# A change to a kernel

A Trainium2 kernel in raw Bass. Each change is traced through the code before it is run; then its result is given, and at the end why.

## The inputs

From the reference program:

~~~python
D_MODEL = 1024
BATCH = 1
SEQ = 1024
DEPTH = 1
HEAD_DIM = D_MODEL // 16
ATTN_HEADS = 8
ATTN_KV_HEADS = 2
ATTN_GROUP = ATTN_HEADS // ATTN_KV_HEADS
ATTN_WIDTH = ATTN_HEADS * HEAD_DIM
KV_WIDTH = ATTN_KV_HEADS * HEAD_DIM
WINDOW = 128
BLOCK = 128
ROPE_THETA = 10000.0
POOL_WINDOWS = (2, 4, 8, 16)
POOL_GROUPS = 4
POOL_WIDTH = D_MODEL - ATTN_WIDTH
POOL_CH = POOL_WIDTH // POOL_GROUPS
MIX_WIDTH = ATTN_WIDTH + POOL_WIDTH
IN_WIDTH = ATTN_WIDTH + 2 * KV_WIDTH + POOL_WIDTH
PEER_HEADS = 8
PEER_N_KEYS = 128
PEER_N_EXPERTS = PEER_N_KEYS * PEER_N_KEYS
PEER_TOPK = 16
PEER_QDIM = 256
PEER_HALF = PEER_QDIM // 2
PEER_CHUNK = 128
DEEPNORM_ALPHA = (2.0 * DEPTH) ** 0.25
DEEPNORM_BETA = (8.0 * DEPTH) ** -0.25
LN_EPS = 1e-5
kernel_name = "hybrid_swa_sink_pool_peer_deepnorm_adaln"
_drawn_inputs = setup_inputs
def setup_inputs(seed: int = 0) -> dict:
    key = jax.random.key(seed)
    ks = jax.random.split(key, 20)
    def nrm(k, shape, s):
        return jax.random.normal(k, shape, jnp.float32) * s
    col_scale = jnp.concatenate([
        jnp.ones((ATTN_WIDTH + KV_WIDTH,), jnp.float32),
        jnp.full((KV_WIDTH + POOL_WIDTH,), DEEPNORM_BETA, jnp.float32)])
    return {
        "x": nrm(ks[0], (BATCH, SEQ, D_MODEL), 1.0),
        "c": nrm(ks[1], (BATCH, D_MODEL), 1.0),
        "w_ada": nrm(ks[2], (DEPTH, D_MODEL, 6 * D_MODEL), 0.1 * D_MODEL ** -0.5),
        "b_ada": nrm(ks[3], (DEPTH, 6 * D_MODEL), 0.02),
        "w_in": nrm(ks[4], (DEPTH, D_MODEL, IN_WIDTH), D_MODEL ** -0.5) * col_scale,
        "attn_sinks": nrm(ks[5], (DEPTH, ATTN_HEADS), 1.0),
        "w_pool": nrm(ks[6], (DEPTH, POOL_GROUPS, POOL_CH, POOL_CH), POOL_CH ** -0.5),
        "pool_scale": 1.0 + nrm(ks[7], (DEPTH, POOL_WIDTH), 0.02),
        "w_out": nrm(ks[8], (DEPTH, MIX_WIDTH, D_MODEL), DEEPNORM_BETA * MIX_WIDTH ** -0.5),
        "ln1_g": 1.0 + nrm(ks[9], (DEPTH, D_MODEL), 0.02),
        "ln1_b": nrm(ks[10], (DEPTH, D_MODEL), 0.02),
        "w_pq": nrm(ks[11], (DEPTH, D_MODEL, PEER_HEADS * PEER_QDIM), D_MODEL ** -0.5),
        "peer_k1": nrm(ks[12], (DEPTH, PEER_N_KEYS, PEER_HALF), PEER_HALF ** -0.5),
        "peer_k2": nrm(ks[13], (DEPTH, PEER_N_KEYS, PEER_HALF), PEER_HALF ** -0.5),
        "peer_u": nrm(ks[14], (DEPTH, PEER_N_EXPERTS, D_MODEL), D_MODEL ** -0.5),
        "peer_v": nrm(ks[15], (DEPTH, PEER_N_EXPERTS, D_MODEL), DEEPNORM_BETA),
        "ln2_g": 1.0 + nrm(ks[16], (DEPTH, D_MODEL), 0.02),
        "ln2_b": nrm(ks[17], (DEPTH, D_MODEL), 0.02),
    }
def setup_inputs(seed=0):
    import zlib
    import numpy as np
    out = dict(_drawn_inputs(seed))
    spreads = {}
    factors = {'attn_sinks': 8.0, 'pool_scale': 3.447, 'ln2_g': 2.86, 'ln2_b': 2.874}
    for name, (base, spread) in spreads.items():
        noise = np.random.default_rng([zlib.crc32(name.encode()), seed]).standard_normal(out[name].shape)
        drawn = base * np.exp(spread * noise) if base else spread * noise
        out[name] = __import__('jax').numpy.asarray(drawn.astype(out[name].dtype))
    for name, factor in factors.items():
        out[name] = (out[name] * factor).astype(out[name].dtype)
    return out
~~~

## The kernel

This version passes the check below. Parts that the changes do not touch are left out, as marked.

~~~python
from contextlib import ExitStack
import concourse.bass as bass
from concourse import mybir
ALU = mybir.AluOpType
ACT = mybir.ActivationFunctionType
AX = mybir.AxisListType
F32 = mybir.dt.float32
F32R = mybir.dt.float32r
BF16 = mybir.dt.bfloat16
U32 = mybir.dt.uint32
P = 128
D = 1024
DC = D // P
SEQ = 1024
TILES = SEQ // P
HD = 64
HALF = HD // 2
HEADS, KV_HEADS = 8, 2
QW, KVW = HEADS * HD, KV_HEADS * HD
POOLS = (2, 4, 8, 16)
PG = len(POOLS)
PW = D - QW
PEER_HEADS, KEYS, TOPK = 8, 128, 16
NQ = 2 * PEER_HEADS
EXPERTS = KEYS * KEYS
ALPHA = 2.0 ** 0.25
EPS = 1e-5
NEG = -1e30
LOWEST = -3.0e38
NB = 512
RECTS = ((0, 2, 16), (2, 8, 5), (8, 16, 1))
CAND = sum((a1 - a0) * w for a0, a1, w in RECTS)
ROW_START = [sum((min(a, a1) - a0) * w for a0, a1, w in RECTS if a > a0) for a in range(TOPK)]
NTH = TOPK - 1
HALF_T = 64
PIECES = SEQ // HALF_T
C_IDENT = 0
C_IOTA = C_IDENT + P
C_START = C_IOTA + P
C_DSTART = C_START + NTH
C_WIDTH = C_DSTART + NTH
M_MASK = 0
M_BAND = M_MASK + 4 * P
M_COS = M_BAND + PG * 3 * P
M_SIN = M_COS + TILES * HALF
M_WIDTH = M_SIN + TILES * HALF
class Chain:
    def __init__(self, eng, sem):
        self.eng, self.sem, self.n = eng, sem, 0
    def step(self, ins):
        ins.then_inc(self.sem, 1)
        self.n += 1
    def wait(self):
        self.eng.wait_ge(self.sem, self.n)
    def link(self, ins):
        self.step(ins)
        self.wait()
    def clear(self):
        self.wait()
        self.eng.sem_clear(self.sem)
        self.n = 0
def modulation(nc, d, keep):
    CH = 6 * D // NB
    RING = 3
    with ExitStack() as ctx:
        sb = lambda n, s, t=F32: ctx.enter_context(nc.sbuf_tensor(n, s, t))
        sem = lambda n: ctx.enter_context(nc.semaphore(n))
        c_col = sb("c_col", [P, DC])
        c_act = sb("c_act", [P, DC])
        c_rep = sb("c_rep", [P, DC, P])
        ones = sb("ones", [1, P])
        bias = sb("bias", [1, RING, NB])
        wada = sb("wada", [P, RING, DC, NB])
        pool_row = sb("pool_row", [PG, P])
        ps = [ctx.enter_context(nc.psum_tensor(f"ps_mod{i}", [P, NB], F32)) for i in range(2)]
        ps_turn = ctx.enter_context(nc.psum_tensor("ps_turn", [P, PG], F32))
        c_in, const_in, silu_done = sem("c_in"), sem("const_in"), sem("silu_done")
        ones_set, rep_ready = sem("ones_set"), sem("rep_ready")
        w_in = [sem(f"wada_in{i}") for i in range(RING)]
        mod_sum, mod_out = sem("mod_sum"), sem("mod_out")
        gate2_out, turned = sem("gate2_out"), sem("pool_turned")
        pool_ready, rows_in = sem("pool_ready"), sem("ada_rows_in")
        block = ctx.enter_context(nc.Block())
        w_view = d["w_ada"].rearrange("a (p j) n -> (a p) j n", j=DC)
        @block.sync
        def _(sp):
            sp.dma_start(c_col[:, :], d["c"].rearrange("a (p j) -> (a p) j", j=DC)).then_inc(c_in, 16)
            for n in range(CH):
                if n >= RING:
                    sp.wait_ge(mod_sum, n - RING + 1)
# ... lines 91 to 97 stand in the diff
        @block.gpsimd
        def _(pool):
            nc.gpsimd.memset(ones[:, :], 1.0).then_inc(ones_set, 1)
        @block.scalar
        def _(act):
            act.dma_start(keep["const"][:, :], d["const"]).then_inc(const_in, 16)
            act.dma_start(keep["mix_const"][:, :], d["mix_const"]).then_inc(keep["mix_in"], 16)
            act.dma_start(pool_row[:, :], d["pool_scale"].rearrange("a (g p) -> (a g) p", p=P)).then_inc(rows_in, 16)
            act.wait_ge(c_in, 16)
            nc.scalar.activation(c_act[:, :], c_col[:, :], ACT.Silu).then_inc(silu_done, 1)
        @block.tensor
        def _(pe):
            pe.wait_ge(const_in, 16)
            pe.wait_ge(rows_in, 16)
            nc.tensor.transpose(ps_turn[:, 0:PG], pool_row[:, :], keep["const"][0:PG, 0:PG]).then_inc(turned, 1)
            pe.wait_ge(rep_ready, 1)
            pe.wait_ge(ones_set, 1)
            for n in range(CH):
                pe.wait_ge(w_in[n % RING], 32 * (n // RING + 1))
                if n >= 2:
                    pe.wait_ge(mod_out, n - 1)
                for j in range(DC):
                    nc.tensor.matmul(ps[n % 2][:, :], c_rep[:, j, :], wada[:, n % RING, j, :], start=(j == 0), stop=False)
                nc.tensor.matmul(ps[n % 2][:, :], ones[:, :], bias[:, n % RING, :],
                                 start=False, stop=True).then_inc(mod_sum, 1)
        @block.vector
        def _(dve):
            dve.wait_ge(silu_done, 1)
            for j in range(DC):
                last = nc.vector.tensor_copy(c_rep[:, j, :], c_act[:, j:j + 1].to_broadcast([P, P]))
            last.then_inc(rep_ready, 1)
            dve.wait_ge(turned, 1)
            nc.vector.tensor_copy(keep["pool_col"][:, :], ps_turn[:, :]).then_inc(pool_ready, 1)
            for n in range(CH):
                dve.wait_ge(mod_sum, n + 1)
                kind = n * NB // D
# ... lines 134 to 143 stand in the diff
        sem = lambda n: ctx.enter_context(nc.semaphore(n))
        ps = lambda n, w: ctx.enter_context(nc.psum_tensor(n, [P, w], F32))
        const, mix_const, mod, h2T = keep["const"], keep["mix_const"], keep["mod"], keep["h2T"]
        ident = const[:, C_IDENT:C_IDENT + P]
        w_in, w_out = keep["w_in"], keep["w_out"]
        w_pool = sb("w_pool", [P, PG, P])
        ln_g, ln_b = sb("ln1_gain", [P, D]), sb("ln1_bias", [P, D])
        sink = sb("sink", [P, HEADS])
        xt, xr = sb("x_tile", [P, D]), sb("x_residual", [P, D])
        h, hT = sb("h_tile", [P, D]), sb("hT", [P, DC, P])
        rot_a, rot_b = sb("rot_a", [P, 10 * HD]), sb("rot_b", [P, 10 * HD])
        qk = sb("qk", [P, 10 * HD])
        qT, kT = sb("qT", [P, 4, P]), sb("kT", [P, 2, P])
        v, pin = sb("v", [P, 2, KVW]), sb("pool_in", [P, 2, PW])
        s = sb("scores", [P, 2, 4, 2 * P])
        pT = sb("probsT", [P, 8, P])
        small = sb("small", [P, 5, HEADS])
        pooledT = rot_a[:, 0:PW]
        mixT = sb("mixT", [P, DC, P])
        y, h2 = sb("y", [P, D]), sb("h2", [P, D])
        stats, mv, rstd = sb("stats", [P, 2, 6]), sb("mean_var", [P, 2]), sb("rstd", [P, 2])
        power = sb("power", [P, 1])
        ps_t, ps_p, ps_s, ps_o = ps("ps_t", 2 * NB), ps("ps_p", 3 * NB), ps("ps_s", 2 * NB), ps("ps_o", NB)
        w_ready, x_in, xr_in, x1_out = sem("mix_rows_in"), sem("x_in"), sem("xr_in"), sem("x1_out")
        zeroed = sem("zeroed")
        h_ready, h_turned, hT_ready, proj_done = sem("h_ready"), sem("h_turned"), sem("hT_ready"), sem("proj_done")
        rope_done, qk_turned, qkT_ready, vp_ready = sem("rope_done"), sem("qk_turned"), sem("qkT_ready"), sem("vp_ready")
        scores_done, s_ready, negm_ready, exp_done = sem("scores_done"), sem("s_ready"), sem("negm_ready"), sem("exp_done")
        rden_ready, probs_ready, pT_done, pT_ready = sem("rden_ready"), sem("probs_ready"), sem("pT_done"), sem("pT_ready")
        pv_done, mixa_ready, pooled_done, pooledT_ready = sem("pv_done"), sem("mixa_ready"), sem("pooled_done"), sem("pooledT_ready")
        y_done, mixb_ready, out_done, out_taken, res_done = (
            sem("y_done"), sem("mixb_ready"), sem("out_done"), sem("out_taken"), sem("res_done"))
        var_ready, rstd_ready, x1_ready, h2_ready = sem("var_ready"), sem("rstd_ready"), sem("x1_ready"), sem("h2_ready")
        h2_turned, h2T_ready = sem("h2_turned"), sem("h2T_ready")
        dve_chain, pool_chain = sem("dve_chain1"), sem("pool_chain1")
        block = ctx.enter_context(nc.Block())
        x_view = d["x"].rearrange("a (t p) n -> (a t) p n", p=P)
        def over_tiles(eng, body):
            body(0)
            body(1)
            with eng.Fori(2, TILES - 1) as i:
                body(i)
            body(TILES - 1)
        first = lambda i: isinstance(i, int) and i == 0
        final_tile = lambda i: isinstance(i, int) and i == TILES - 1
        @block.sync
        def _(sp):
            sp.dma_start(xt[:, :], x_view[0]).then_inc(x_in, 16)
            def store_x1(i):
# ... lines 193 to 204 stand in the diff
            store_x1(TILES - 1)
            sp.wait_ge(x1_out, 16 * TILES)
        @block.gpsimd
        def _(pool):
            nc.gpsimd.memset(kT[:, 0, :], 0.0).then_inc(zeroed, 1)
            nc.gpsimd.memset(v[:, 0, :], 0.0).then_inc(zeroed, 1)
            nc.gpsimd.memset(pin[:, 0, :], 0.0).then_inc(zeroed, 1)
            nc.gpsimd.memset(power[:, :], -0.5).then_inc(zeroed, 1)
            chain = Chain(pool, pool_chain)
            def make_h(i):
                pool.wait_ge(x_in, 16 * i + 16)
                if at_least(i, 1):
                    pool.wait_ge(h_turned, i)
                chain.link(nc.gpsimd.tensor_tensor(h[:, :], xt[:, :], mod[:, 1, :], ALU.mult))
                nc.gpsimd.tensor_tensor(h[:, :], h[:, :], mod[:, 0, :], ALU.add).then_inc(h_ready, 1)
                chain.clear()
            def make_h2(i):
                pool.wait_ge(var_ready, i + 1)
                nc.gpsimd.tensor_tensor(rstd[:, 0:1], rstd[:, 1:2], power[:, :], ALU.pow).then_inc(rstd_ready, 1)
                if at_least(i, 1):
                    pool.wait_ge(h2_turned, i)
                pool.wait_ge(x1_ready, i + 1)
                chain.link(nc.gpsimd.tensor_tensor(h2[:, :], y[:, :], mod[:, 4, :], ALU.mult))
                nc.gpsimd.tensor_tensor(h2[:, :], h2[:, :], mod[:, 3, :], ALU.add).then_inc(h2_ready, 1)
                chain.clear()
            def body(i):
                if not final_tile(i):
                    make_h(i + 1)
                if not first(i):
                    make_h2(i - 1)
            make_h(0)
            over_tiles(pool, body)
            make_h2(TILES - 1)
        @block.scalar
        def _(act):
            for dst, name in ((ln_g, "ln1_g"), (ln_b, "ln1_b")):
                act.dma_start(dst[:, :], d[name].to_broadcast([P, D])).then_inc(w_ready, 16)
            act.dma_start(sink[:, :], d["attn_sinks"].to_broadcast([P, HEADS])).then_inc(w_ready, 16)
            act.dma_start(w_pool[:, :, :], d["w_pool"].rearrange("a g p n -> (a p) g n")).then_inc(w_ready, 16)
            def take_hT(i):
                act.wait_ge(h_turned, i + 1)
                nc.scalar.activation(hT[:, :, :], ps_t[:, :].rearrange("p (j t) -> p j t", t=P), ACT.Copy).then_inc(hT_ready, 1)
            def take_values(i):
                act.wait_ge(proj_done, i + 1)
                nc.scalar.activation(pin[:, 1, :], ps_p[:, 2 * NB:3 * NB], ACT.Copy)
                act.wait_ge(rope_done, i + 1)
                nc.scalar.activation(v[:, 1, :], ps_p[:, QW + KVW:QW + 2 * KVW], ACT.Copy).then_inc(vp_ready, 1)
            def take_h2T(i):
                act.wait_ge(h2_turned, i + 1)
                nc.scalar.activation(h2T[:, :, bass.ds(i * P, P)], ps_t[:, :].rearrange("p (j t) -> p j t", t=P), ACT.Copy).then_inc(h2T_ready, 1)
            def body(i):
# ... lines 256 to 261 stand in the diff
                    act.wait_ge(negm_ready, 2 * i + r + 1)
                    for n in range(4):
                        hd = 4 * r + n
                        nc.scalar.activation(s[:, r, n, :], s[:, r, n, :], ACT.Exp, bias=small[:, 1, hd:hd + 1],
                                             accum_out=small[:, 2, hd:hd + 1])
                    last = nc.scalar.activation(small[:, 3, 4 * r:4 * r + 4], small[:, 3, 4 * r:4 * r + 4], ACT.Exp)
                    last.then_inc(exp_done, 1)
                for r in range(2):
                    act.wait_ge(exp_done, 2 * i + r + 1)
                    act.wait_ge(rden_ready, 2 * i + r + 1)
                    for n in range(4):
                        hd = 4 * r + n
# ... lines 274 to 287 stand in the diff
                    nc.scalar.activation(pin[:, 0, :], pin[:, 1, :], ACT.Copy).then_inc(moved, 1)
                    act.wait_ge(moved, i + 1)
                    take_values(i + 1)
            moved = ctx.enter_context(nc.semaphore("block_moved"))
            take_hT(0)
            take_values(0)
            over_tiles(act, body)
            take_h2T(TILES - 1)
# ... lines 296 to 310 stand in the diff
                for at, src, width in ((0, 0, QW), (QW, QW, 2 * KVW), (2 * NB, QW + 2 * KVW, PW)):
                    for j in range(DC):
                        last = nc.tensor.matmul(ps_p[:, at:at + width], hT[:, j, :], w_in[:, j, src:src + width],
                                                start=(j == 0), stop=(j == DC - 1))
                last.then_inc(proj_done, 1)
            def turn_h2(i):
                pe.wait_ge(h2_ready, i + 1)
                for j in range(DC):
                    last = nc.tensor.transpose(ps_t[:, j * P:(j + 1) * P], h2[:, j * P:(j + 1) * P], ident)
                last.then_inc(h2_turned, 1)
            def body(i):
                pe.wait_ge(rope_done, i + 1)
# ... lines 323 to 329 stand in the diff
                pe.wait_ge(vp_ready, i + 1)
                for g in range(PG):
                    own = M_BAND + (3 * g + (0 if first(i) else 1)) * P
                    prev = M_BAND + (3 * g + 2) * P
                    out = ps_o[:, g * P:(g + 1) * P]
                    nc.tensor.matmul(out, pin[:, 1, g * P:(g + 1) * P], mix_const[:, own:own + P], start=True, stop=False)
# ... lines 336 to 341 stand in the diff
                    for n in range(4):
                        last = nc.tensor.matmul(ps_s[:, n * 2 * P:(n + 1) * 2 * P], qT[HD * r:HD * r + HD, n, :],
                                                kT[HD * r:HD * r + HD, :, :], start=True, stop=True)
                    last.then_inc(scores_done, 1)
                score_round(0)
                pe.wait_ge(pooledT_ready, i + 1)
                for g in range(PG):
                    last = nc.tensor.matmul(ps_o[:, g * P:(g + 1) * P], w_pool[:, g, :],
                                            pooledT[:, g * P:(g + 1) * P], start=True, stop=True)
                last.then_inc(y_done, 1)
                pe.wait_ge(s_ready, 2 * i + 1)
# ... lines 353 to 369 stand in the diff
                        for k in range(2):
# ... lines 371 to 376 stand in the diff
                for half in range(2):
                    for j in range(DC):
# ... lines 379 to 384 stand in the diff
        @block.vector
        def _(dve):
# ... lines 387 to 393 stand in the diff
                cos = mix_const[:, bass.ds(i * HALF + M_COS, HALF)]
                sin = mix_const[:, bass.ds(i * HALF + M_SIN, HALF)]
                ra = rot_a[:, :].rearrange("p (n a c) -> p n a c", a=2, c=HALF)
                rb = rot_b[:, :].rearrange("p (n a c) -> p n a c", a=2, c=HALF)
                qk4 = qk[:, :].rearrange("p (n a c) -> p n a c", a=2, c=HALF)
                for a in range(2):
                    V.tensor_tensor(ra[:, :, a, :], src[:, :, a, :], cos.unsqueeze(1).to_broadcast([P, 10, HALF]), ALU.mult)
                    last = V.tensor_tensor(rb[:, :, a, :], src[:, :, 1 - a, :], sin.unsqueeze(1).to_broadcast([P, 10, HALF]), ALU.mult)
                chain.link(last)
                for a, op in ((0, ALU.subtract), (1, ALU.add)):
                    by_pair = lambda t: t[:, 0:HEADS, a, :].rearrange("p (g j) c -> p g j c", g=2)
                    V.tensor_tensor(qk4[:, 0:HEADS, a, :].rearrange("p (j g) c -> p g j c", g=2), by_pair(ra), by_pair(rb), op)
                    last = V.tensor_tensor(qk4[:, HEADS:, a, :], ra[:, HEADS:, a, :], rb[:, HEADS:, a, :], op)
                last.then_inc(rope_done, 1)
            def scores_and_max(i, r):
                hs = slice(4 * r, 4 * r + 4)
                dve.wait_ge(scores_done, 2 * i + r + 1)
                mask = mix_const[:, M_MASK:M_MASK + 2 * P] if first(i) else mix_const[:, M_MASK + 2 * P:M_MASK + 4 * P]
                V.scalar_tensor_tensor(s[:, r, :, :], ps_s[:, :].rearrange("p (n k) -> p n k", n=4), HD ** -0.5,
                                       mask.unsqueeze(1).to_broadcast([P, 4, 2 * P]), ALU.mult, ALU.add).then_inc(s_ready, 1)
                dve.wait_ge(s_ready, 2 * i + r + 1)
                chain.link(V.tensor_reduce(small[:, 0, hs], s[:, r, :, :], AX.X, ALU.max))
                chain.link(V.tensor_tensor(small[:, 0, hs], small[:, 0, hs], sink[:, hs], ALU.max))
                V.tensor_tensor(small[:, 3, hs], sink[:, hs], small[:, 0, hs], ALU.subtract)
                V.tensor_scalar(small[:, 1, hs], small[:, 0, hs], -1.0, None, ALU.mult).then_inc(negm_ready, 1)
            def denominators(i, r):
                hs = slice(4 * r, 4 * r + 4)
                dve.wait_ge(exp_done, 2 * i + r + 1)
                chain.link(V.tensor_tensor(small[:, 0, hs], small[:, 2, hs], small[:, 3, hs], ALU.add))
                V.reciprocal(small[:, 4, hs], small[:, 0, hs]).then_inc(rden_ready, 1)
            def norm_stats(i):
                dve.wait_ge(res_done, i + 1)
                V.bn_stats(stats[:, 0, :], y[:, 0:NB])
                chain.link(V.bn_stats(stats[:, 1, :], y[:, NB:D]))
                chain.link(V.bn_aggr(mv[:, :], stats[:, :, :]))
                V.tensor_scalar_add(rstd[:, 1:2], mv[:, 1:2], EPS).then_inc(var_ready, 1)
                chain.step(V.scalar_tensor_tensor(y[:, :], y[:, :], mv[:, 0:1], ln_g[:, :], ALU.subtract, ALU.mult))
            def norm_apply(i):
                chain.wait()
                dve.wait_ge(rstd_ready, i + 1)
                V.scalar_tensor_tensor(y[:, :], y[:, :], rstd[:, 0:1], ln_b[:, :], ALU.mult, ALU.add).then_inc(x1_ready, 1)
            def residual(i):
                dve.wait_ge(out_done, i + 1)
                if at_least(i, 1):
                    dve.wait_ge(x1_out, 16 * i)
                V.tensor_tensor(y[:, :], ps_s[:, :], mod[:, 2, :], ALU.mult).then_inc(out_taken, 1)
                dve.wait_ge(out_taken, i + 1)
                dve.wait_ge(xr_in, 16 * i + 16)
# ... lines 442 to 449 stand in the diff
                                keep["pool_col"][:, :].unsqueeze(2).to_broadcast([P, PG, P]), ALU.mult).then_inc(mixb_ready, 1)
                if not first(i):
                    norm_stats(i - 1)
                denominators(i, 0)
                denominators(i, 1)
                if not first(i):
                    norm_apply(i - 1)
                if not final_tile(i):
                    rope(i + 1)
                residual(i)
                chain.clear()
            rope(0)
            over_tiles(dve, body)
            norm_stats(TILES - 1)
            norm_apply(TILES - 1)
def in_pairs(eng, count, body, straight=1):
    for n in range(2 * straight):
        body(n, n % 2)
    with eng.Fori(straight, count // 2 - 1) as m:
        body(2 * m, 0)
        body(2 * m + 1, 1)
    body(count - 2, 0)
    body(count - 1, 1)
def at_least(n, k):
    return not isinstance(n, int) or n >= k
def one(view, n):
    if isinstance(n, int):
        return view[:, n]
    return view[:, bass.ds(n, 1)].rearrange("p m j n -> p (m j) n")
def queries(nc, d, keep):
    with ExitStack() as ctx:
        sb = lambda n, s, t=F32: ctx.enter_context(nc.sbuf_tensor(n, s, t))
        sem = lambda n: ctx.enter_context(nc.semaphore(n))
        ps = lambda n, w: ctx.enter_context(nc.psum_tensor(n, [P, w], F32))
        const, h2T, h_part = keep["const"], keep["h2T"], (keep["h_hi"], keep["h_lo"])
        ident = const[:, C_IDENT:C_IDENT + P]
        k_rows, keysT = sb("key_rows", [P, 2, P]), sb("keysT", [P, 2, P])
        w_raw = sb("wq_raw", [P, 2, DC, P])
        w_part = (sb("wq_hi", [P, 2, DC, P], F32R), sb("wq_lo", [P, 2, DC, P], F32R))
        qT = sb("queriesT", [P, 2, SEQ])
        score = sb("score_rows", [P, 2, TILES, P])
        ps_q = [ps(f"ps_q{e}", 2 * NB) for e in range(2)]
        ps_s = [ps(f"ps_s{e}", 2 * NB) for e in range(2)]
        keys_in, keys_turned, keysT_ready = sem("keys_in"), sem("keys_turned"), sem("keysT_ready")
        hi_ready, lo_ready = sem("h2_hi_ready"), sem("h2_lo_ready")
        w_in = [sem(f"wq_in{e}") for e in range(2)]
        whi_ready, wlo_ready = sem("wq_hi_ready"), sem("wq_lo_ready")
        q_done, qT_ready, s_done, s_ready = sem("q_done"), sem("qT_ready"), sem("s_done"), sem("s_rows_ready")
        stored = [sem(f"scores_stored{e}") for e in range(2)]
        block = ctx.enter_context(nc.Block())
        w_view = d["w_pq"].rearrange("a (j p) (m n) -> (a p) m j n", p=P, n=P)
        s_view = d["scores_keep"].rearrange("t p (m k) -> p m t k", k=KEYS)
        @block.sync
        def _(sp):
            sp.dma_start(k_rows[:, 0, :], d["peer_k1"].rearrange("a k c -> (a k) c")).then_inc(keys_in, 16)
            sp.dma_start(k_rows[:, 1, :], d["peer_k2"].rearrange("a k c -> (a k) c")).then_inc(keys_in, 16)
            def body(n, e):
                if at_least(n, 2):
                    sp.wait_ge(wlo_ready, n - 1)
                sp.dma_start(w_raw[:, e, :, :], one(w_view, n)).then_inc(w_in[e], 16)
            in_pairs(sp, NQ, body)
        @block.gpsimd
        def _(pool):
            def body(n, e):
                pool.wait_ge(s_ready, n + 1)
                pool.wait_ge(keys_in, 32)
                pool.dma_start(one(s_view, n), score[:, e, :, :]).then_inc(stored[e], 16)
            in_pairs(pool, NQ, body)
            for e in range(2):
                pool.wait_ge(stored[e], 16 * PEER_HEADS)
        @block.scalar
        def _(act):
            def w_hi(n, e):
                act.wait_ge(w_in[e], 8 * (n - e) + 16)
                if at_least(n, 2):
                    act.wait_ge(q_done, n - 1)
                nc.scalar.activation(w_part[0][:, e, :, :], w_raw[:, e, :, :], ACT.Copy).then_inc(whi_ready, 1)
            def body(n, e):
                if not isinstance(n, int) or n < NQ - 1:
                    w_hi(n + 1, 1 - e)
                act.wait_ge(q_done, n + 1)
                if at_least(n, 2):
                    act.wait_ge(s_done, n - 1)
                nc.scalar.activation(qT[:, e, :], ps_q[e][:, :], ACT.Copy).then_inc(qT_ready, 1)
            act.wait_ge(keys_turned, 1)
            nc.scalar.activation(keysT[:, :, :], ps_s[0][:, 0:2 * P].rearrange("p (a k) -> p a k", a=2), ACT.Copy).then_inc(keysT_ready, 1)
            w_hi(0, 0)
            for j in range(DC):
                nc.scalar.activation(h_part[0][:, j, :], h2T[:, j, :], ACT.Copy).then_inc(hi_ready, 1)
            in_pairs(act, NQ, body)
        @block.tensor
        def _(pe):
# ... lines 542 to 546 left out
            def key_scores(n, e):
                pe.wait_ge(qT_ready, n + 1)
                if at_least(n, 2):
# ... lines 550 to 553 left out
            def body(n, e):
# ... lines 555 to 558 left out
                if at_least(n, 2):
                    pe.wait_ge(qT_ready, n - 1)
                for half in range(2):
                    k = 0
                    for a, b in ((0, 0), (1, 0), (0, 1)):
                        if fresh and half == 0 and a == 1:
                            pe.wait_ge(wlo_ready, 1)
                        for j in range(DC):
                            if fresh and half == 0 and (a, b) != (1, 0):
                                pe.wait_ge(hi_ready if b == 0 else lo_ready, j + 1)
                            last = nc.tensor.matmul(ps_q[e][:, half * NB:(half + 1) * NB], w_part[a][:, e, j, :],
                                                    h_part[b][:, j, half * NB:(half + 1) * NB], start=(k == 0), stop=(k == 3 * DC - 1))
# ... lines 571 to 577 left out
        def _(dve):
            V = nc.vector
            def w_lo(n, e):
                dve.wait_ge(whi_ready, n + 1)
                if at_least(n, 2):
                    dve.wait_ge(q_done, n - 1)
                V.tensor_tensor(w_part[1][:, e, :, :], w_raw[:, e, :, :], w_part[0][:, e, :, :].bitcast(F32), ALU.subtract).then_inc(wlo_ready, 1)
            def rows_out(n, e):
                dve.wait_ge(s_done, n + 1)
                if at_least(n, 2):
                    dve.wait_ge(stored[e], 8 * (n - e))
                V.tensor_copy(score[:, e, :, :], ps_s[e][:, :].rearrange("p (t k) -> p t k", k=P)).then_inc(s_ready, 1)
            def body(n, e):
                if not isinstance(n, int) or n < NQ - 1:
                    w_lo(n + 1, 1 - e)
                if at_least(n, 1):
                    rows_out(n - 1, 1 - e)
            w_lo(0, 0)
            for j in range(DC):
# ... lines 597 to 600 left out
def routing(nc, d, keep):
# ... lines 602 to 606 left out
    with ExitStack() as ctx:
        sb = lambda n, s, t=F32: ctx.enter_context(nc.sbuf_tensor(n, s, t))
        sem = lambda n: ctx.enter_context(nc.semaphore(n))
        ps = lambda n, w: ctx.enter_context(nc.psum_tensor(n, [P, w], F32))
        const, h_part = keep["const"], (keep["h_hi"], keep["h_lo"])
# ... lines 612 to 614 left out
        gates = [keep["h2T"][:, :, :].rearrange("p j n -> p (j n)").rearrange("p (k t) -> p k t", t=HALF_T),
# ... lines 616 to 641 left out
        same = sb("same_key", [P, 2, UNIT, P], BF16)
        u_raw = sb("u_raw", [P, 2, D])
        uT = (sb("uT_hi", [P, 2, DC, P], F32R), sb("uT_lo", [P, 2, DC, P], F32R))
        hid = sb("hid", [P, 2, SEQ])
        ps_u, ps_g = ps("ps_u", 2 * NB), ps("ps_gate", 2 * NB)
        ps_h = [ps(f"ps_h{e}", 2 * NB) for e in range(2)]
# ... lines 648 to 703 left out
        def _(pool):
            def load_scores(i):
                pool.dma_start(sc[:, :, :].rearrange("p n k -> p (n k)"), d["scores_keep"][i]).then_inc(scores_in, 16)
            def gate_unit(tile, unit):
                slot = unit % 2
                n = tile * UNITS + unit
                if at_least(n, 2):
# ... lines 711 to 727 left out
        def _(act):
            def u_hi(e, step, fresh=False):
                act.wait_ge(u_turned, step + 1)
                nc.scalar.activation(uT[0][:, e, :, :], ps_u[:, :].rearrange("p (j k) -> p j k", k=P), ACT.Copy).then_inc(uhi_ready, 1)
            def lo_rows(tile, unit):
                slot = unit % 2
                act.wait_ge(same_ready, tile * UNITS + unit + 1)
                for t in range(UNIT):
                    tok = slice(unit * UNIT + t, unit * UNIT + t + 1)
                    last = nc.scalar.activation(hot2[:, slot, t, 1, :], same[:, slot, t, :], ACT.Copy, scale=gate_part[1][:, tok])
                last.then_inc(lo_hot_ready, 1)
            def pair(i, c, step0, tile, units, unit0):
# ... lines 740 to 742 left out
                for e in range(2):
# ... lines 744 to 752 left out
                    if at_least(step, 2):
# ... lines 754 to 767 left out
            def take_routes(i):
                act.wait_ge(route_turned, i + 1)
                nc.scalar.activation(routeT[:, :, :], ps_g[:, 0:3 * P].rearrange("p (n t) -> p n t", t=P), ACT.Copy).then_inc(routeT_ready, 1)
# ... lines 771 to 774 left out
        def _(pe):
            def turn(e, step):
                pe.wait_ge(u_in[e], 8 * (step - e) + 16)
                if at_least(step, 1):
                    pe.wait_ge(ulo_ready, step)
                for j in range(DC):
                    last = nc.tensor.transpose(ps_u[:, j * P:(j + 1) * P], u_raw[:, e, j * P:(j + 1) * P], ident)
                last.then_inc(u_turned, 1)
            def hidden(e, step, quarter):
                half = quarter // 2
                if quarter == 0:
                    pe.wait_ge(ulo_ready, step + 1)
                    if at_least(step, 2):
                        pe.wait_ge(gelu_done, step - 1)
                products = [(a, b, j) for a, b in ((0, 0), (0, 1), (1, 0)) for j in range(DC)]
                for n in range(quarter % 2 * len(products) // 2, (quarter % 2 + 1) * len(products) // 2):
                    a, b, j = products[n]
                    last = nc.tensor.matmul(ps_h[e][:, half * NB:(half + 1) * NB], uT[a][:, e, j, :],
                                            h_part[b][:, j, half * NB:(half + 1) * NB],
# ... lines 794 to 796 left out
            def gate_unit(tile, unit):
# ... lines 798 to 801 left out
                for t in range(UNIT):
                    if t % (UNIT // FILLS) == 0 and at_least(n, 1):
# ... lines 804 to 821 left out
            def turn_routes(i):
                pe.wait_ge(route_ready, i + 1)
                if at_least(i, 1):
# ... lines 825 to 832 left out
        def _(dve):
# ... lines 834 to 941 left out
            def hot_rows(tile, unit):
# ... lines 943 to 945 left out
                if at_least(n, 2):
# ... lines 947 to 954 left out
            def take_gates(tile, unit):
                half, n = unit // (UNITS // 2), tile * UNITS + unit
                if unit % (UNITS // 2) == 0 and at_least(tile, 1):
                    dve.wait_ge(stored[half], 16 * tile)
                for f in range(FILLS):
                    dve.wait_ge(gate_done, FILLS * n + f + 1)
                    at = (unit * UNIT + f * UNIT // FILLS) % HALF_T
                    sums = ps_g[:, f * NB:(f + 1) * NB].rearrange("p (t a k) -> p k t a", a=2, k=KEYS)
# ... lines 963 to 997 left out
def outputs(nc, d, keep):
    G4 = 4
    GROUPS = KEYS // G4
    with ExitStack() as ctx:
        sb = lambda n, s, t=F32: ctx.enter_context(nc.sbuf_tensor(n, s, t))
        sem = lambda n: ctx.enter_context(nc.semaphore(n))
        ps = lambda n, w: ctx.enter_context(nc.psum_tensor(n, [P, w], F32))
        acc = keep["acc"]
# ... lines 1006 to 1010 left out
        ps_a = [ps(f"ps_a{e}", 2 * NB) for e in range(2)]
        ps_y = [ps(f"ps_y{b}", NB) for b in range(4)]
# ... lines 1013 to 1036 left out
        def _(sp):
            def body(g, slot):
                for e in range(G4):
                    step, raw, pr = G4 * g + e, e % 2, e // 2
                    if at_least(step, 2):
                        sp.wait_ge(gated, step - 1)
                    sp.dma_start(hid[:, raw, :], one2(hid_view, step)).then_inc(h_in[raw], 16)
                    if e % 2 == 0:
                        if at_least(g, 1):
# ... lines 1046 to 1048 left out
                    if at_least(step, 2):
# ... lines 1050 to 1084 left out
        def _(act):
            def body(g, slot):
                for e in range(G4):
                    step, raw = G4 * g + e, e % 2
                    act.wait_ge(v_in[raw], 16 * (2 * g + e // 2) + 16)
                    if at_least(g, 2) and e == 0:
                        act.wait_ge(y_done, (g - 1) * YP)
                    nc.scalar.activation(v_part[0][:, slot, e, :], v_raw[:, raw, :], ACT.Copy).then_inc(vhi_ready, 1)
                    act.wait_ge(gated, step + 1)
                    nc.scalar.activation(a_part[0][:, slot, e, :], ps_a[raw][:, :], ACT.Copy).then_inc(ahi_ready, 1)
            in_pairs(act, GROUPS, body)
            act.wait_ge(alo_ready, KEYS)
            for n in range(TILES + 1):
                if n < TILES:
# ... lines 1099 to 1101 left out
                    nc.scalar.activation(ps_a[n % 2][:, :], x1_rows[n // 2][:, n % 2, :], ACT.Copy, scale=ALPHA).then_inc(x1_scaled, 1)
                if n:
# ... lines 1104 to 1106 left out
                    nc.scalar.activation(acc[:, t, :], acc[:, t, :], ACT.Copy, scale=rstd[:, t, 0:1]).then_inc(scaled, 1)
        @block.tensor
        def _(pe):
            def body(g, slot):
                pe.wait_ge(alo_ready, G4 * g + G4)
                pe.wait_ge(vlo_ready, G4 * g + G4)
                for t in range(TILES):
                    if t >= 2 or at_least(g, 1):
                        pe.wait_ge(y_added, g * YP + 2 * t - 2)
                    for half in range(2):
                        n = 0
                        for e in range(G4):
                            for a, b in ((0, 0), (0, 1), (1, 0)):
                                last = nc.tensor.matmul(ps_y[(2 * t + half) % 4][:, :], a_part[a][:, slot, e, t * P:(t + 1) * P],
                                                        v_part[b][:, slot, e, half * NB:(half + 1) * NB],
# ... lines 1122 to 1126 left out
        def _(dve):
            V = nc.vector
            def add_out(g, q):
                t, half = q // 2, q % 2
                dve.wait_ge(y_done, g * YP + q + 1)
                if q == 0 and at_least(g, 1):
                    dve.wait_ge(y_added, g * YP)
                dst = acc[:, t, half * NB:(half + 1) * NB]
                if at_least(g, 1):
# ... lines 1136 to 1138 left out
            def body(g, slot):
                for e in range(G4):
# ... lines 1141 to 1143 left out
                    if at_least(step, 2):
# ... lines 1145 to 1147 left out
                    for q in range(BESIDE[e], BESIDE[e + 1]):
                        if at_least(g, 1):
# ... lines 1150 to 1152 left out
                for q in range(BESIDE[G4], YP):
                    if at_least(g, 1):
                        add_out(g - 1, q)
            chain = Chain(dve, dve_chain)
            def norm(t):
# ... lines 1158 to 1161 left out
                V.bn_stats(stats[:, t, 0, :], z[:, 0:NB])
                chain.link(V.bn_stats(stats[:, t, 1, :], z[:, NB:D]))
# ... lines 1164 to 1179 left out
def build(nc, d):
# ... lines 1181 to 1185 left out
    keep = {}
    with ExitStack() as ctx:
        sb = lambda n, s, t=F32: ctx.enter_context(nc.sbuf_tensor(n, s, t))
        keep["h2T"] = keep["acc"] = sb("h2T_then_sums", [P, DC, SEQ])
        with nc.sbuf_tensor("const", [P, C_WIDTH], F32) as const:
            keep["const"] = const
            with ExitStack() as mix:
                msb = lambda n, s: mix.enter_context(nc.sbuf_tensor(n, s, F32))
                keep["mod"], keep["pool_col"] = msb("mod", [P, 6, D]), msb("pool_col", [P, PG])
                keep["w_in"], keep["w_out"] = msb("w_in", [P, DC, QW + 2 * KVW + PW]), msb("w_out", [P, DC, D])
                keep["mix_const"] = msb("mix_const", [P, M_WIDTH])
                keep["mix_in"] = mix.enter_context(nc.semaphore("mix_weights_in"))
                modulation(nc, d, keep)
                mixing(nc, d, keep)
            with nc.sbuf_tensor("h_hi", [P, DC, SEQ], F32R) as h_hi, nc.sbuf_tensor("h_lo", [P, DC, SEQ], F32R) as h_lo:
                keep["h_hi"], keep["h_lo"] = h_hi, h_lo
                queries(nc, d, keep)
                routing(nc, d, keep)
        outputs(nc, d, keep)
_INS = ['x', 'c', 'w_ada', 'b_ada', 'w_in', 'attn_sinks', 'w_pool', 'pool_scale', 'w_out', 'ln1_g', 'ln1_b',
        'w_pq', 'peer_k1', 'peer_k2', 'peer_u', 'peer_v', 'ln2_g', 'ln2_b']
def shape_constants():
# ... lines 1208 to 1216 left out
    for g, w in enumerate(POOLS):
        own = (s <= t) & (t - s < w)
        prev = t + P - s < w
        first = np.where(own, 1.0 / np.minimum(t + 1, w), 0.0) - (s == t)
        for n, band_of in enumerate((first, own / w - (s == t), prev / w)):
# ... lines 1222 to 1251 left out
~~~

## The check

Each version is built for the chip and then run in the instruction-level simulator with its race detector on. The run must end, and the outputs must be finite and agree with the reference within bounds. A version can fail by a data race, a semaphore race, a deadlock, NaN or inf, wrong values, a read of memory that it has not written, or a refusal by the build. The simulator fills memory that was never written with NaN and refuses most reads of bytes that still belong to an earlier tile. The race detector takes semaphore waits and drains, with what follows from them, as order. Queue order serves between TensorE's matmuls and transposes, except in the row-tile case below; on another engine it does not order a compute instruction's write after an earlier compute instruction's read, whatever the distance. It also counts as data races, when nothing orders them, two engines on one PSUM bank and 32-partition quadrant, reads included; two matmuls from different row tiles of one tiling mode into one bank and quadrant; and two Pool instructions in which different Q7 cores both read or both write the same 16 partitions, the cores being counted from each operand's start partition. A wait on an engine's compute instruction covers its earlier compute instructions. Most reads of SBUF or PSUM bytes last written under another tensor's name are refused, padding included.

## Change 1, to the kernel above

~~~diff
--- before.py
+++ after.py
@@ -91,7 +91,9 @@
                 sp.dma_start(wada[:, n % RING, :, :],
                              w_view[:, :, n * NB:(n + 1) * NB]).then_inc(w_in[n % RING], 16)
                 sp.dma_start(bias[:, n % RING, :], d["b_ada"][:, n * NB:(n + 1) * NB]).then_inc(w_in[n % RING], 16)
-            load_mix_weights(sp, d, keep)
+                if CH - DC <= n + 1 < CH:
+                    load_mix_weights(sp, d, keep, n + 1 - (CH - DC))
+            load_mix_weights(sp, d, keep, DC - 1)
             sp.wait_ge(mod_out, CH)
             sp.dma_start(d["gate2_keep"], keep["mod"][:, 5, :]).then_inc(gate2_out, 16)
             sp.wait_ge(gate2_out, 16)
@@ -134,10 +136,9 @@
                 one = 0.0 if kind in (0, 3) else 1.0
                 at = (n * NB) % D
                 nc.vector.tensor_scalar_add(keep["mod"][:, kind, at:at + NB], ps[n % 2][:, :], one).then_inc(mod_out, 1)
-def load_mix_weights(sp, d, keep):
-    ready = keep["mix_in"]
-    sp.dma_start(keep["w_in"][:, :, :], d["w_in"].rearrange("a (j p) n -> (a p) j n", p=P)).then_inc(ready, 16)
-    sp.dma_start(keep["w_out"][:, :, :], d["w_out"].rearrange("a (j p) n -> (a p) j n", p=P)).then_inc(ready, 16)
+def load_mix_weights(sp, d, keep, j):
+    for name in ("w_in", "w_out"):
+        sp.dma_start(keep[name][:, j, :], d[name].rearrange("a (j p) n -> (a p) j n", p=P)[:, j, :]).then_inc(keep["mix_in"], 16)
 def mixing(nc, d, keep):
     with ExitStack() as ctx:
         sb = lambda n, s, t=F32: ctx.enter_context(nc.sbuf_tensor(n, s, t))
@@ -193,12 +194,12 @@
                 sp.wait_ge(x1_ready, i + 1)
                 sp.dma_start(d["x1_keep"][i], y[:, :]).then_inc(x1_out, 16)
             def body(i):
+                if not final_tile(i):
+                    sp.wait_ge(h_ready, i + 1)
+                    sp.dma_start(xt[:, :], x_view[i + 1]).then_inc(x_in, 16)
                 if not first(i):
                     sp.wait_ge(res_done, i)
                 sp.dma_start(xr[:, :], x_view[i]).then_inc(xr_in, 16)
-                if not final_tile(i):
-                    sp.wait_ge(h_ready, i + 1)
-                    sp.dma_start(xt[:, :], x_view[i + 1]).then_inc(x_in, 16)
                 if not first(i):
                     store_x1(i - 1)
             over_tiles(sp, body)
@@ -256,6 +257,8 @@
                 act.wait_ge(qk_turned, i + 1)
                 nc.scalar.activation(qT[:, :, :], ps_t[:, 0:4 * P].rearrange("p (j t) -> p j t", t=P), ACT.Copy)
                 nc.scalar.activation(kT[:, 1, :], ps_t[:, 4 * P:5 * P], ACT.Copy).then_inc(qkT_ready, 1)
+                act.wait_ge(pooled_done, i + 1)
+                nc.scalar.activation(pooledT[:, :], ps_o[:, :], ACT.Copy).then_inc(pooledT_ready, 1)
                 if not final_tile(i):
                     take_hT(i + 1)
                 for r in range(2):
@@ -274,14 +277,17 @@
                         last = nc.scalar.activation(s[:, r, n, :], s[:, r, n, :], ACT.Copy, scale=small[:, 4, hd:hd + 1])
                     last.then_inc(probs_ready, 1)
                 for r in range(2):
-                    act.wait_ge(pT_done, 2 * i + r + 1)
-                    if r or not first(i):
-                        act.wait_ge(pv_done, 2 * i + r)
-                    nc.scalar.activation(pT[:, :, :], ps_t[:, :].rearrange("p (j t) -> p j t", t=P), ACT.Copy).then_inc(pT_ready, 1)
+                    for f in range(2):
+                        n = 4 * i + 2 * r + f
+                        act.wait_ge(pT_done, n + 1)
+                        if r or not first(i):
+                            act.wait_ge(pv_done, n - 1)
+                        nc.scalar.activation(pT[:, 4 * f:4 * f + 4, :], ps_t[:, f * NB:(f + 1) * NB].rearrange("p (j t) -> p j t", t=P),
+                                             ACT.Copy).then_inc(pT_ready, 1)
+                act.wait_ge(pv_done, 4 * i + 4)
+                nc.scalar.activation(mixT[:, 0:4, :], ps_o[:, :].rearrange("p (j t) -> p j t", t=P), ACT.Copy).then_inc(mixa_ready, 1)
                 if not first(i):
                     take_h2T(i - 1)
-                act.wait_ge(pv_done, 2 * i + 2)
-                nc.scalar.activation(mixT[:, 0:4, :], ps_o[:, :].rearrange("p (j t) -> p j t", t=P), ACT.Copy).then_inc(mixa_ready, 1)
                 if not final_tile(i):
                     nc.scalar.activation(kT[:, 0, :], kT[:, 1, :], ACT.Copy)
                     nc.scalar.activation(v[:, 0, :], v[:, 1, :], ACT.Copy)
@@ -296,15 +302,16 @@
         @block.tensor
         def _(pe):
             pe.wait_ge(zeroed, 4)
-            pe.wait_ge(keep["mix_in"], 48)
+            pe.wait_ge(keep["mix_in"], 16 * (1 + 2 * DC))
             pe.wait_ge(w_ready, 64)
-            def project(i):
+            def turn_h(i):
                 pe.wait_ge(h_ready, i + 1)
                 if at_least(i, 1):
                     pe.wait_ge(qkT_ready, i)
                 for j in range(DC):
                     last = nc.tensor.transpose(ps_t[:, j * P:(j + 1) * P], h[:, j * P:(j + 1) * P], ident)
                 last.then_inc(h_turned, 1)
+            def project(i):
                 if at_least(i, 1):
                     pe.wait_ge(vp_ready, i)
                 pe.wait_ge(hT_ready, i + 1)
@@ -323,7 +330,7 @@
                 if at_least(i, 2):
                     pe.wait_ge(h2T_ready, i - 1)
                 elif i == 1:
-                    pe.wait_ge(pT_ready, 2)
+                    pe.wait_ge(pT_ready, 4)
                 for j in range(4):
                     nc.tensor.transpose(ps_t[:, j * P:(j + 1) * P], qk[:, j * P:(j + 1) * P], ident)
                 nc.tensor.transpose(ps_t[:, 4 * P:5 * P], qk[:, QW:QW + KVW], ident).then_inc(qk_turned, 1)
@@ -336,6 +343,8 @@
                     last = nc.tensor.matmul(out, pin[:, 0, g * P:(g + 1) * P], mix_const[:, prev:prev + P], start=False, stop=True)
                 last.then_inc(pooled_done, 1)
                 pe.wait_ge(qkT_ready, i + 1)
+                if not final_tile(i):
+                    turn_h(i + 1)
                 if not first(i):
                     pe.wait_ge(out_taken, i)
                 def score_round(r):
@@ -353,17 +362,15 @@
                 score_round(1)
                 if not final_tile(i):
                     project(i + 1)
-                for r in range(2):
-                    pe.wait_ge(probs_ready, 2 * i + r + 1)
-                    if r:
-                        pe.wait_ge(pT_ready, 2 * i + 1)
-                    for n in range(8):
+                def turn_probs(r, f):
+                    if f == 0:
+                        pe.wait_ge(probs_ready, 2 * i + r + 1)
+                    for n in range(4 * f, 4 * f + 4):
                         last = nc.tensor.transpose(ps_t[:, n * P:(n + 1) * P], s[:, r, n // 2, (n % 2) * P:(n % 2 + 1) * P], ident)
                     last.then_inc(pT_done, 1)
-                    if r == 0:
-                        pe.wait_ge(mixb_ready, i + 1)
-                    pe.wait_ge(pT_ready, 2 * i + r + 1)
-                    for n in range(4):
+                def mix_values(r, f):
+                    pe.wait_ge(pT_ready, 4 * i + 2 * r + f + 1)
+                    for n in range(2 * f, 2 * f + 2):
                         hd = 4 * r + n
                         at = HD * (hd % 2)
                         out = ps_o[at:at + HD, (hd // 2) * P:(hd // 2 + 1) * P]
@@ -371,6 +378,15 @@
                             last = nc.tensor.matmul(out, v[:, k, r * HD:(r + 1) * HD], pT[:, 2 * n + k, :],
                                                     start=(k == 0), stop=(k == 1))
                     last.then_inc(pv_done, 1)
+                turn_probs(0, 0)
+                turn_probs(0, 1)
+                pe.wait_ge(mixb_ready, i + 1)
+                mix_values(0, 0)
+                turn_probs(1, 0)
+                mix_values(0, 1)
+                turn_probs(1, 1)
+                mix_values(1, 0)
+                mix_values(1, 1)
                 if not first(i):
                     turn_h2(i - 1)
                 pe.wait_ge(mixa_ready, i + 1)
@@ -379,6 +395,7 @@
                         last = nc.tensor.matmul(ps_s[:, half * NB:(half + 1) * NB], mixT[:, j, :],
                                                 w_out[:, j, half * NB:(half + 1) * NB], start=(j == 0), stop=(j == DC - 1))
                 last.then_inc(out_done, 1)
+            turn_h(0)
             project(0)
             over_tiles(pe, body)
             turn_h2(TILES - 1)
@@ -387,7 +404,7 @@
             chain = Chain(dve, dve_chain)
             V = nc.vector
             dve.wait_ge(w_ready, 64)
-            dve.wait_ge(keep["mix_in"], 48)
+            dve.wait_ge(keep["mix_in"], 16 * (1 + 2 * DC))
             def rope(i):
                 dve.wait_ge(proj_done, i + 1)
                 src = ps_p[:, 0:10 * HD].rearrange("p (n a c) -> p n a c", a=2, c=HALF)
@@ -442,8 +459,6 @@
                 V.scalar_tensor_tensor(y[:, :], xr[:, :], ALPHA, y[:, :], ALU.mult, ALU.add).then_inc(res_done, 1)
             def body(i):
                 scores_and_max(i, 0)
-                dve.wait_ge(pooled_done, i + 1)
-                V.tensor_copy(pooledT[:, :], ps_o[:, :]).then_inc(pooledT_ready, 1)
                 scores_and_max(i, 1)
                 dve.wait_ge(y_done, i + 1)
                 V.tensor_tensor(mixT[:, 4:8, :], ps_o[:, :].rearrange("p (g t) -> p g t", g=PG),
~~~

### Trace

1. The hunks, in order.
 a. `modulation`, SP: `load_mix_weights` goes from one call to a call per row block inside the `n` loop, plus one call with `DC - 1` behind the loop.
 b. `load_mix_weights(sp, d, keep, j)`: two DMAs, into `w_in[:, j, :]` and `w_out[:, j, :]`, each adding 16 to `mix_in`.
 c. `mixing`, SP: the `xt` load moves in front of the `xr` load.
 d. ACT: `pooledT` copy from `ps_o` arrives here from DVE.
 e. ACT: `pT` is taken in halves of 4 blocks; `pT_ready` now rises by 4 a tile; the `mixT[:, 0:4]` copy moves in front of `take_h2T`.
 f. PE and DVE: the `mix_in` wait goes from 48 to `16 * (1 + 2 * DC)`.
 g. PE: `turn_h` is split from `project` and placed after `qkT_ready`; the tile 1 wait becomes `pT_ready` 4.
 h. PE: probability turns and value products in halves; `pT_done` and `pv_done` rise by 4 a tile.
 i. DVE: the `pooledT` copy is removed.

2. Hunk a, by hand. `CH = 6 * D // NB` = 6144 / 512 = 12 and `DC` = 8, so `CH - DC` = 4. The condition `CH - DC <= n + 1 < CH` is 4 <= n+1 < 12, so n = 3 to 10. The argument is `n + 1 - (CH - DC)`. First trip n = 3: j = 0. Middle n = 6: j = 3. n = 9: j = 6. n = 10: n+1 = 11 < 12, j = 7. n = 11: n+1 = 12, no call. The loop therefore issues j = 0 to 7, all eight blocks. Then `load_mix_weights(sp, d, keep, DC - 1)` issues j = 7 once more.

3. Question: does anything order the second write of block 7 after the first? First: n = 10 issues the DMAs into `w_in[:, 7, :]` and `w_out[:, 7, :]`. After that SP runs n = 11: `sp.wait_ge(mod_sum, n - RING + 1)` with value 9, two DMAs into slot 2, then the second block 7 pair. `mod_sum` 9 is PE's chunk 8, which waited only on `w_in[2]` (the wada semaphore) for chunks 2, 5 and 8. Those DMAs were issued before the block 7 pair and signal another semaphore. No instruction in `modulation` waits on `mix_in` in the printed code; the wait on SP between the pairs covers nothing of it. The two pairs are on one SP queue, but the Trainium skill's DMA page says completion there is not FIFO, and that only the full completion semaphore tells that data has landed. So two writes of the same SBUF bytes, `w_in[:, 7, :]` (1280 columns of fp32 per partition), are unordered. Equal source data does not order them. This is a write-write data race, met inside `modulation`.

4. Hunk f against the count. Increments to `mix_in`: `mix_const` gives 16, nine calls of two DMAs give 288, in all 304. The waits ask for 16 * 17 = 272. In the passing code 16 + 32 = 48 matched all increments. Now PE and DVE can pass 272 with two DMAs' worth of increments outstanding, and which ones is open. PE's reads of `w_in[:, j, src:src + width]` in `project` can thus meet the second write of block 7, or even an unlanded other block. That is a second data race, and also a wait that different increments can meet. The DMA page warns that DMAs sharing one semaphore can fill each other's count. Both come after the race of step 3 in program time.

5. Shapes of b: `keep["w_in"][:, j, :]` is [128, 1280], and the source `rearrange(...)[:, j, :]` is [128, 1280]; `w_out` likewise with 1024. Dim 0 carries the partitions. Legal.

6. Hunk c. `xt` reload for i+1 waits `h_ready` i+1, which POOL raises in `make_h(i)` after both tensor ops. `xr` reload still waits `res_done` i. POOL's `make_h(1)` in body 0 needs `x_in` 32, issued after `h_ready` 1. The move makes no cycle, since `h_ready` does not hang on `xr` of tile i.

7. Hunks d and i. `pooledT` is `rot_a[:, 0:PW]`. DVE's last reads of `rot_a` are in `rope(i)`; PE's body starts with `pe.wait_ge(rope_done, i + 1)` and then raises `pooled_done`, which ACT waits for. DVE overwrites `rot_a` in `rope(i + 1)`, after `dve.wait_ge(y_done, i + 1)`, and the y matmuls waited `pooledT_ready`. Bank of `ps_o`: PE writes y only after that wait. This closes.

8. Hunk g. `turn_h(i + 1)` writes both banks of `ps_t` behind `pe.wait_ge(qkT_ready, i + 1)`, so ACT's reads of qT and kT are finished. ACT's `take_hT(i + 1)` overwrites `hT` after `h_turned` i+2, an increment issued on PE behind all `project(i)` matmuls. `project(i + 1)` waits `hT_ready` i+2 before `turn_probs` rewrites `ps_t`. For cycles: ACT stands at `pooled_done` i+1 before `take_hT`; PE raises it before `turn_h`, after `vp_ready` i+1, which ACT raised in the preceding body. Tile 0 uses `turn_h(0)`, `project(0)`. Closed.

9. Hunks e and h, tile 0: ACT n = 0 waits `pT_done` 1, n = 1 waits 2; PE turns (0,0) into bank 0 and (0,1) into bank 1, so ACT reading bank 0 beside PE's bank 1 does not collide. n = 2 waits `pT_done` 3 and `pv_done` 1; PE issues `mix_values(0, 0)` before `turn_probs(1, 0)`. Half f of `pT` was last read by product n-2, whose count is n-1: the wait is exact. `turn_probs(1, 0)` rewrites bank 0 after `pT_ready` 1, `turn_probs(1, 1)` rewrites bank 1 after `pT_ready` 2. Middle tile i = 3: n = 12 waits `pv_done` 11, already reached when PE ended tile 2. Last tile i = 7: final `pv_done` is 32 = 4 * 7 + 4. `turn_h2(i - 1)` comes after `pT_ready` 4i+4.

10. Order of mixT and h2T: ACT copies `ps_o` after `pv_done` 4i+4, then takes `h2_turned`. PE turns h2 before waiting `mixa_ready`, and ACT needs nothing from PE past `pv_done`. The tile 1 wait of `pT_ready` 4 equals tile 0's total. No deadlock.

11. Weighing. The reordered tile loop holds. The fault lies in the weight loading: block 7 is sent twice with no wait between, certain on every schedule, and it comes first. The wait of 272 against 304 increments follows in `mixing` and could be reported as a semaphore race, but later. The forecast is a data race on `w_in[:, 7, :]` in `modulation`.

Verdict before the run: it fails with a data race (chance of passing: 4 in 100).

### Result

The version failed with a data race.

~~~text
RaceCondition: Single-core race (core 0)
WRITE(w_in) without proper synchronization with prior op WRITE(w_in) that updates mix_weights_in to 256, but this WRITE only waited on mix_weights_in >= 0. Both are SDMA packets (numbered per (queue, engine) ring, over the whole run, in the order their producers registered them): prior is packets on HWDGE queue of SP (qSPDynamicHW) engines 0,1,2,3,4,5,6,7,8,9,10,11,12,13,14,15 (#37 on engine 0); current is packets on HWDGE queue of SP (qSPDynamicHW) engines 0,1,2,3,4,5,6,7,8,9,10,11,12,13,14,15 (#41 on engine 0): same ring (engine 0), but no packet from #37 up to (not including) #41 carries DM [cut]
Prior Instruction I-97 :  SP DMACopy out=[dt.float32@w_in_set+8960:[[10240, 128], [1, 1280]]] in=[dt.float32@in_w_in_dram_set+1146880:[[1280, 128], [1, 1280]]] queue=qSPDynamicHW mode=Copy oob_is_err=True cce_op=AluOpType.bypass single_packet=False ant_dge_precooked=True  update:S[mix_weights_in]+=16
Current Instruction I-102 :  SP DMACopy out=[dt.float32@w_in_set+8960:[[10240, 128], [1, 1280]]] in=[dt.float32@in_w_in_dram_set+1146880:[[1280, 128], [1, 1280]]] queue=qSPDynamicHW mode=Copy oob_is_err=True cce_op=AluOpType.bypass single_packet=False ant_dge_precooked=True  update:S[mix_weights_in]+=16
~~~

## Trying a fix

Step 3 found it: I-97 and I-102 both write `w_in` from offset 8960 = 7 * 1280, block 7, and no wait separates them. A repair can load that block once; dropping the trailing call also brings step 4's total of 304 to the awaited 272.

~~~diff
--- before.py
+++ after.py
@@ -94,5 +94,4 @@
                 if CH - DC <= n + 1 < CH:
                     load_mix_weights(sp, d, keep, n + 1 - (CH - DC))
-            load_mix_weights(sp, d, keep, DC - 1)
             sp.wait_ge(mod_out, CH)
             sp.dma_start(d["gate2_keep"], keep["mod"][:, 5, :]).then_inc(gate2_out, 16)
~~~

The loop alone covers j = 0 to 7 at n = 3 to 10, so every block of `w_in` and `w_out` is written once. `mix_in` ends at 16 + 8 * 32 = 272, exactly what PE and DVE await, so no increment stays uncounted. The remaining risk is a fault in the reordered tile loop that the early race hid; the bank, buffer and deadlock arguments of steps 6 to 10 hold on recounting, which makes a pass likely. Chance of passing: 92 in 100.

The patched version failed with a data race.

~~~text
PsumBankConflict: PSUM bank conflict (core 0): PE WRITE(ps_t) and the earlier Activation READ(ps_t) both use PSUM bank 0, partitions 0-31, and nothing orders them: the earlier instruction is Activation instruction #268 and engine PE is only synchronized with Activation instructions through #267. Two engines may not access one 2048-byte PSUM bank within the same 32-partition quadrant at the same time, reads included and whether or not their bytes overlap (here partitions 0-127 on Activation and 0-127 on PE): the bank is one single-ported RAM per partition and the hardware does not arbitrate. On trn2 the NEFF runs to completion and NRT reports TRAINIUM_NC_ERROR_TYPE_PSUM_COLLISION (NRT_EXEC_COMPLETED_WITH_ERR, code 1004), a colliding read can return corrupted data and a colliding Activation or DVE write is mostly dropped; measured for every pairing of a PE write, an Activation read or write and a DVE read or write in one block, clean across quadrants and across banks. Order the two with a semaphore wait, or put them on different banks. (neuron-cc's scheduler fences such pairs, in a pas
~~~

### A second try, on top of the first

The `w_in` race is gone; the first cause held, and a fault that it hid now shows. PE writes `ps_t`, synchronized with ACT only through #267, while ACT's read #268 is open; the end of the message is cut. Counting modulation and the DMAs, #267 is tile 7's `mixT` copy and #268 is `take_h2T(6)`. Hunk e moved the copy in front of `take_h2T(i - 1)`, so `mixa_ready` no longer covers that read. Tiles 2 to 7 wait for `h2T_ready` before reusing `ps_t`; the closing `turn_h2(TILES - 1)` waits only for `h2_ready`, whose chain reaches ACT through `mixa_ready`. It needs `h2T_ready` 7, one count per tile 1 to 7. A wait there keeps the new copy order; step 10 missed this closing turn.

~~~diff
--- before.py
+++ after.py
@@ -398,4 +398,5 @@
             project(0)
             over_tiles(pe, body)
+            pe.wait_ge(h2T_ready, TILES - 1)
             turn_h2(TILES - 1)
         @block.vector
~~~

`take_h2T(0)` to `take_h2T(6)` raise `h2T_ready` to 7, so the new wait orders the last read before the closing transposes. ACT needs only `h2_turned` 7 for it, raised in PE's tile 7, so no cycle arises; the eighth increment follows `h2_turned` 8 and so comes after the wait. Other reuses of `ps_t` keep their waits. A further hidden fault, likely only in the reordered tile loop, is the remaining risk and weighs little. Chance of passing: 93 in 100.

The patched version passed the check.

The run confirms that block 7 was sent twice and that the closing turn lacked order behind ACT's read of `ps_t`; the patched version was not run on a chip. Together the patches cure both faults. The added wait bars only the overlap of that read with the closing transposes, which is the fault itself. The first try's "steps 6 to 10 hold on recounting" is false for step 10, which makes no bank argument for the closing turn. No run tested the other hunks alone.

## Why change 1 failed

The rule comes from the message and agrees with the Trainium skill's DMA page: one queue does not order two writes. Before the change each of the two tensors was loaded once, by one DMA, so no second write existed.

The second fault's rule is the message's, and the skill's PSUM page gives it too: a PE write and an ACT read may not meet in one bank and 32-partition quadrant without a wait. Before the change ACT read h2T's turn ahead of the `mixT` copy, so PE's wait for `mixa_ready` covered that read.

On a chip the reported pair alone would be harmless: both DMAs carry the same DRAM bytes. The loose count of 272 out of 304 is a separate doubt. `sp.wait_ge(gate2_out, 16)` likely covers it, since the DMA page says a semaphore write lands after earlier writes of its engine, provided the end of the block joins the engines (not printed, not run).

The trace in hindsight. Steps 2 and 3 decided the first failure. Step 3 is false in "waited only on `w_in[2]`": chunk 8 also waits for `mod_out` 7. Step 11 is false in "The reordered tile loop holds". Step 10 gives the order of `mixT` and h2T rightly and weighs deadlock, but it leaves out the closing `turn_h2(7)`, which the second run refused. It is false in "ACT needs nothing from PE past `pv_done`", which holds for the `mixT` copy only: `take_h2T(i - 1)` waits for `h2_turned` i, which PE raises after the tile's last `pv_done`. PE raises it before it waits for `mixa_ready`, so the finding of no deadlock stands. Step 4's loose count, 272 against 304, is right and is gone in the patched version; the data race that step 4 draws from it is not established, since the wait on `gate2_out` likely covers those writes.

To carry over. When one load is split into per-block loads inside a loop, list every index the loop and the trailing call issue, and compare the increment total with the wait. When a copy moves ahead of another on its engine, find which later wait had covered the one left behind, through to the epilogue.
